# A change to a kernel

A Trainium2 kernel in raw Bass. Each change is traced through the code before it is run; then its result is given, and at the end why.

## The inputs

From the reference program:

~~~python
D_MODEL = 1024
BATCH = 1
SEQ = 512
DEPTH = 2
MLA_HEADS = 8
QK_NOPE_DIM = 64
QK_ROPE_DIM = 32
V_HEAD_DIM = 64
Q_LORA_RANK = 384
KV_LORA_RANK = 256
ROPE_THETA = 10000.0
Q_BLOCK = 128
MLA_WIDTH = MLA_HEADS * V_HEAD_DIM
POOL_WINDOWS = (2, 4, 8, 16)
POOL_GROUP_DIM = 64
POOL_WIDTH = len(POOL_WINDOWS) * POOL_GROUP_DIM
SG_HEADS = 4
SG_HEAD_DIM = 64
SG_WIDTH = SG_HEADS * SG_HEAD_DIM
SG_CHUNK = 128
D_MIX = MLA_WIDTH + POOL_WIDTH + SG_WIDTH
IN_COLS = Q_LORA_RANK + KV_LORA_RANK + QK_ROPE_DIM + POOL_WIDTH + 2 * SG_WIDTH
D_FF = -(-(8 * D_MODEL) // (3 * 256)) * 256
EPS = 1e-6
GRID_W = 64
CTX_LEN = 256
N_EVEN = (DEPTH + 1) // 2
N_ODD = DEPTH // 2
H_A = 4
DK_A = 128
DV_A = 128
H_B = 4
DK_B = 64
DV_B = 128
CONV_W = 3
CHUNK = 32
MIX_W = H_A * DV_A + H_B * DV_B
N_HEADS_C = 8
N_KV_C = 2
GROUP_C = N_HEADS_C // N_KV_C
HEAD_DIM = 128
AXIS_DIM = HEAD_DIM // 2
D_QKV_C = (N_HEADS_C + 2 * N_KV_C) * HEAD_DIM
D_FF_2 = ((8 * D_MODEL // 3 + 255) // 256) * 256
def setup_inputs(seed=0):
    out = dict(first_inputs(seed))
    for name, value in second_inputs(seed + 1).items():
        if name != "x":
            out[name + "_2"] = value
    return out
def setup_inputs(seed=0):
    import zlib
    import numpy as np
    out = dict(_drawn_inputs(seed))
    spreads = {}
    factors = {'q_norm': 8.0,
     'kv_norm': 6.834,
     'norm_g_2': 2.742,
     'hgrn_lb_2': 4.798,
     'ab_out_g_2': 8.0,
     'attn_qk_g_2': 8.0}
    for name, (base, spread) in spreads.items():
        noise = np.random.default_rng([zlib.crc32(name.encode()), seed]).standard_normal(out[name].shape)
        drawn = base * np.exp(spread * noise) if base else spread * noise
        out[name] = __import__('jax').numpy.asarray(drawn.astype(out[name].dtype))
    for name, factor in factors.items():
        out[name] = (out[name] * factor).astype(out[name].dtype)
    return out
~~~

## The kernel

This version passes the check below. Parts that the changes do not touch are left out, as marked.

~~~python
from contextlib import ExitStack, contextmanager
import numpy as np
import concourse.bass as bass
from concourse import mybir
F32 = mybir.dt.float32
F32R = mybir.dt.float32r
I32 = mybir.dt.int32
ALU = mybir.AluOpType
ACT = mybir.ActivationFunctionType
AX = mybir.AxisListType
P = 128
T = 512
TC = 256
D = 1024
KD = D // P
# ... lines 16 to 31 left out
class Tally:
    def __init__(self, known):
        self.known, self.n, self.marks, self.bodies, self.loop = known, {}, {}, {}, {}
    def did(self, engine, *names):
        self.n[engine] = self.n.get(engine, 0) + 1
        self.also(engine, *names)
        return 1
# ... lines 39 to 42 left out
    def at(self, engine, name, i=None):
        marks, bodies = self.known
        if not marks:
            return 1
        n, loop = marks[engine, name]
        if loop is None:
            return n
        body, times = bodies[engine, loop]
        return n + (times - 1 if i is None else i) * body
    def now(self, engine):
        where = self.loop.get(engine)
        n = self.n.get(engine, 0)
# ... lines 55 to 59 left out
    def peeled(self, engine, name):
        start = self.n.get(engine, 0)
# ... lines 62 to 66 left out
    def turns(self, engine, handle, name, times, done=0):
        start = self.n.get(engine, 0)
# ... lines 69 to 72 left out
        body = self.n.get(engine, 0) - start
        self.bodies[engine, name] = (body, times)
        self.n[engine] = start + body * times
def tables():
# ... lines 77 to 125 left out
    at, parts = {}, []
    for name, a in cols.items():
        a = np.ascontiguousarray(a, np.float32)
        at[name] = (sum(x.shape[1] for x in parts), a.shape[1])
        parts.append(a)
    return np.concatenate(parts, axis=1), at
def build(nc, a, out, scratch, known):
    tally = Tally(known)
    did, at, now = tally.did, tally.at, tally.now
    ctx = ExitStack()
    with ctx:
        lowest = (nc.sbuf_base + 31) // 32 * 32
        top = nc.sbuf_base + nc.sbuf_bytes_remaining
        def size(shape):
            return 4 * int(np.prod(shape[1:]))
        def place(name, shape, dtype, offset):
            assert offset + size(shape) <= top, (name, offset, top)
            return nc.alloc_sbuf_tensor_at(name, list(shape), dtype, offset=offset)
        cursor = [lowest]
        def keep(name, shape, dtype=F32):
            t = place(name, shape, dtype, cursor[0])
            cursor[0] += (size(shape) + 31) // 32 * 32
            return t
        def lay(start, *wanted):
            made = []
            for name, shape, dtype in wanted:
                made.append(place(name, shape, dtype, start))
                start += (size(shape) + 31) // 32 * 32
# ... lines 154 to 159 left out
        sq = keep("sq", [P, 2, T])
        ht = keep("ht", [P, 2, T])
        rstd = keep("rstd", [P, T])
# ... lines 163 to 171 left out
        mcols = keep("mcols", [P, 4, 4, KD])
# ... lines 173 to 218 left out
        class Latent:
            def __init__(self):
                N = T
                self.n, self.N, self.sc = "t", N, N // P
                f = lambda name, *shape: (f"t_{name}", [P, *shape], F32)
                fr = lambda name, *shape: (f"t_{name}", [P, *shape], F32R)
# ... lines 225 to 237 left out
                inner = h_region + 14 * 1024
                self.states, logs = [], inner
# ... lines 240 to 246 left out
                self.colA, self.colW, self.colE, self.ktb, self.kw, cs0, cs1, self.dcol, e = lay(
                    inner, f("colA", N // P, 64), f("colW", N // P, 64), f("colE", N // P, 64), f("ktb", 2, N), f("kw", 2, 64),
# ... lines 249 to 257 left out
        class Pass:
            def __init__(self, n, N, start):
                self.n, self.N = n, N
                f = lambda name, *shape: (f"{n}_{name}", [P, *shape], F32)
                fr = lambda name, *shape: (f"{n}_{name}", [P, *shape], F32R)
# ... lines 263 to 265 left out
        class ContextPass:
            def __init__(self):
                N = TC
                self.n, self.N, self.sc, self.ch = "c", N, N // P, N // CHUNK
                f = lambda name, *shape: (f"c_{name}", [P, *shape], F32)
                fr = lambda name, *shape: (f"c_{name}", [P, *shape], F32R)
# ... lines 272 to 280 left out
                self.y, _ = lay(PT_.last, f("y", KD, N))
# ... lines 282 to 294 left out
                self.y2, _ = lay(PT_.last, f("y2", KD, N))
# ... lines 296 to 298 left out
        PT_ = Latent()
        PC = ContextPass()
        gained, _ = lay(ctxend + 24 * 1024, ("gained", [P, 4, T], F32))
        ctxT, _ = lay(PT_.part, ("ctxT", [P, KD, TC], F32))
        ra_wk, rb_em, _ = lay(arena, ("ra_wk", [P, T], F32), ("rb_em", [P, T], F32))
        held = {"ra": ra_wk[0:64, :], "wk": ra_wk[64:128, :], "rb": rb_em[0:64, :], "em": rb_em[64:128, :], "wi": PT_.bg[0:64, :],
                "ig": ht[0:64, 0, :], "lf": ht[0:64, 1, :], "e": sq[0:64, 0, :], "bl": sq[0:64, 1, :], "m": rstd[0:64, :]}
        HEAD_ORDER = (2, 5, 6, 0, 1, 3, 4, 7)
        def out_bank(n, k):
            return G[(k + 2) % 4 if n == "t" else k % 4]
# ... lines 309 to 320 left out
        five_rows = {"t": lay(PT_.five_at, ("t_five", [P, 5, T], F32))[0],
# ... lines 322 to 327 left out
        G = [ctx.enter_context(nc.psum_tensor(f"G{i}", [P, 512], F32)) for i in range(4)]
        pairs = [ctx.enter_context(nc.psum_tensor(name, [P, 1024], F32)) for name in ("SS", "MM")]
        S, M = ([pair[:, 512 * i:512 * i + 512] for i in range(2)] for pair in pairs)
        JOINT = [pair[:, T - TC:T + T] for pair in pairs]
        IN_BANKS = {"b0.n1", "b0.n2", "b1.n1", "t.n1", "t.n2", "m.n1", "m.n2"}
# ... lines 333 to 338 stand in the diff
        OUT = ((G[0], G[1]), (S[0], S[1]), (M[1], G[2]), (G[3], M[0]))
        def sem(name):
            return ctx.enter_context(nc.semaphore(name))
        pe_done, act_done, dve_done = sem("pe_done"), sem("act_done"), sem("dve_done")
# ... lines 343 to 351 left out
        x_out, x_back, ctx_out, ctx_back = sem("x_out"), sem("x_back"), sem("ctx_out"), sem("ctx_back")
# ... lines 353 to 404 left out
        passes = {"c": (0, 0, 1), "t": (1, 0, 0), "k": (2, 1, 1), "m": (3, 1, 0)}
        def shift(p, part):
            _, l, v = passes[p]
# ... lines 408 to 417 left out
        def _(sp):
            def load(c, pieces):
                assert len(pieces) == sum(pieces_of[c])
                n = pieces_of[c][0]
                for part, some in enumerate((pieces[:n], pieces[n:])):
                    if c >= 2:
                        sp.wait_ge(weights_lo, 2 * (c - 2) + (1 if part == 0 and cut_of[c] <= cut_of[c - 2] else 2))
                    for dst, src in some:
                        sp.dma_start(dst, src).then_inc(raw_loaded[c % 2][part], 16)
            def columns(c, w, c0, cols=2 * P):
                view = slot(c, KD, cols)(raw)
                src = w[:, bass.ds(c0, cols)].rearrange("(k p) m -> p k m", p=P)
                return [(view[:, 2 * q:2 * q + 2, :], src[:, 2 * q:2 * q + 2, :]) for q in range(4)]
# ... lines 431 to 446 left out
            def feed_forward(n, w_g, g0, w_u, u0, w_d):
                for q, count in enumerate(QUARTERS):
                    for j in range(count):
# ... lines 450 to 453 left out
                        for s, (w, at0) in enumerate(((w_g, g0), (w_u, u0))):
                            src = w[:, at0 + t * P:at0 + t * P + P].rearrange("(k p) m -> p k m", p=P)
                            pieces += [(view[:, s, 4 * i:4 * i + 4, :], src[:, 4 * i:4 * i + 4, :]) for i in range(2)]
# ... lines 457 to 460 left out
                    for c in range(first[f"{n}.dn{q}"], first[f"{n}.dn{q}"] + (4 if count == 6 else 2)):
# ... lines 462 to 464 left out
                        src = w_d[first_tile[q] * P:first_tile[q + 1] * P, o:o + cols].rearrange("(k p) m -> p k m", p=P)
                        cuts = [count * i // 4 for i in range(5)]
                        load(c, [(view[:, cuts[i]:cuts[i + 1], :], src[:, cuts[i]:cuts[i + 1], :]) for i in range(4)])
                        modulation(c - 1)
            def column(dst, src, loaded=consts_loaded):
                sp.dma_start(dst, src, allow_slow_non_contiguous=True).then_inc(loaded, 16)
            def small_operands_0():
# ... lines 472 to 476 left out
                for v, name in enumerate(("c_2", "c_ctx_2")):
                    src = a[name][0] if name == "c_2" else a[name]
                    column(cvec[:, :, v:v + 1].rearrange("p k o -> p (k o)"), src.rearrange("(k p) -> p k", p=P))
# ... lines 480 to 500 left out
            def first_block_weights(l):
# ... lines 502 to 517 left out
                for n in range(2):
                    c = first[f"b{l}.uq"] + n
                    view = raw[c % 2][:, 0:1536].rearrange("p (k h m) -> p k h m", k=3, h=4)
                    src = a["w_uq"][l].rearrange("(k p) (h m) -> p k h m", p=P, h=NH)[:, :, 4 * n:4 * n + 4, :]
                    load(c, [(view[:, k, :, d:d + m], src[:, k, :, s0:s0 + m])
# ... lines 523 to 525 left out
                src = a["w_ukv"][l].rearrange("(k p) (h t m) -> p t k h m", p=P, h=NH, t=2)
                load(c, [(view[:, t, k], src[:, t, k]) for t in range(2) for k in range(2)])
# ... lines 528 to 645 left out
        def _(act):
            def here():
                return now("act")
# ... lines 649 to 659 left out
            def square(n, k, src, fresh):
# ... lines 661 to 665 left out
                nc.scalar.activation(sq[:, k % 2, 0:src.shape[-1]], src, ACT.Square).then_inc(act_done, did("act", f"{n}.sq{k}"))
            stats_before = [None]
            def root(n, count, width, bank=M[0]):
                if n == "m.n1":
                    act.wait_ge(pe_done, at("pe", f"{n}.sq{KD - 1}"))
                    nc.scalar.activation(rstd[0:1, :], M[0][0:1, :], ACT.Copy).then_inc(act_done, did("act", f"{n}.row"))
# ... lines 672 to 675 left out
                nc.scalar.activation(result, bank[:, 0:count], ACT.Sqrt, bias=eps[:, 0:1], scale=1.0 / width).then_inc(act_done, did("act", f"{n}.root"))
                root_before[0] = f"{n}.bc"
            def root_of_fresh(n):
                act.wait_ge(dve_done, at("dve", f"{n}.n2.var"))
                nc.scalar.activation(ncol[:, 12:16], squared_x[:, int(n == "m"), :], ACT.Sqrt, bias=eps[:, 0:1], scale=1.0 / D)\
                    .then_inc(act_done, did("act", f"{n}.n2.root"))
                root_before[0] = f"{n}.n2.bc"
            root_before = [None]
            def added_square(n, k, src, fresh):
                fresh(k)
# ... lines 686 to 692 stand in the diff
                    dst = sq[:, k % 2, 0:src.shape[-1]]
                nc.scalar.activation(dst, src, ACT.Square).then_inc(act_done, did("act", f"{n}.sq{k}"))
            def stats(n, K, src, fresh, cols=T, k0=0):
                for k in range(k0, K):
                    (added_square if n in ADDED else square)(n, k, src(k), fresh)
# ... lines 698 to 715 left out
            def feed_forward(n, silu=silu, N=T, between=iter(()), last=None):
                for q, count in enumerate(QUARTERS):
# ... lines 718 to 725 left out
                    for k in range(0, KD, 2):
                        if count == 6 or (k % 4 == 2 and not (last and k == 6)):
                            hi(first[f"{n}.dn{q}"] + (k // 2 if count == 6 else k // 4) + 2)
                        if count == 4 and last:
                            for j in EARLY[last[0]].get(k // 2, ()):
# ... lines 731 to 734 left out
            def first_mixing(l):
# ... lines 736 to 808 left out
                def exponents(s):
# ... lines 810 to 812 left out
                    nc.scalar.activation(pm[:, s % 4, :], SCORES[s % 4][:, :], ACT.Exp, bias=smx[:, s % 4, 1:2], scale=MLA_SCALE,
# ... lines 814 to 836 left out
            def context_columns(x_fresh):
# ... lines 838 to 842 left out
                def gate(d, j):
# ... lines 844 to 846 left out
                    nc.scalar.activation(k[:, j, :], G[j][:, 0:N], ACT.Sigmoid, scale=-1.0).then_inc(act_done, did("act", f"c.k{d}.{j}"))
# ... lines 848 to 899 left out
            def context_recurrence():
                ps, N = PC, TC
                ig, lf, mm_, bl, ra, rb, wi, wk, em = (t[0:64, :] for t in ps.rows)
                def decays(z):
# ... lines 904 to 908 left out
                    nc.scalar.activation(e2, e1, ACT.Exp, scale=-1.0).then_inc(act_done, did("act", f"{m}.e2"))
# ... lines 910 to 937 left out
                nc.scalar.activation(em, em, ACT.Exp, scale=-1.0).then_inc(act_done, did("act", "c.expf"))
# ... lines 939 to 944 left out
                nc.scalar.activation(em, mm_, ACT.Exp, scale=-1.0).then_inc(act_done, did("act", "c.em"))
                act.wait_ge(act_done, here())
                for name, dst, src in zip(("rb", "wi", "em"), ps.both, (rb, wi, em)):
                    nc.scalar.activation(dst[0:64, :], src, ACT.Copy).then_inc(act_done, did("act", f"c.{name}.H"))
# ... lines 949 to 962 left out
                for k in range(KD):
                    o = ps.qa[:, k, :] if k < HA else ps.ob[:, k - HA, :]
                    nc.scalar.activation(ps.rs[:, k, :], o, ACT.Square).then_inc(act_done, did("act", f"c.hs{k}"))
# ... lines 966 to 980 left out
            def final_square(k):
# ... lines 982 to 984 left out
                nc.scalar.activation(sq[:, k % 2, :] if k else rstd[:, :], xT[:, k, :], ACT.Square).then_inc(act_done, did("act", f"fin.sqA{k}"))
                nc.scalar.activation(gained[:, 1 + k % 2 if k else 0, :], xT[:, k, :], ACT.Square, scale=g_final[:, k:k + 1])\
                    .then_inc(act_done, did("act", f"fin.sqB{k}"))
            def final_roots():
                root("fin", T // P, D)
                act.wait_ge(dve_done, at("dve", "t.n1.kept"))
                nc.scalar.activation(ncol[:, 12:16], ncol[:, 12:16], ACT.Sqrt, bias=eps[:, 0:1], scale=1.0 / D).then_inc(act_done, did("act", "t.n1.root"))
# ... lines 992 to 1010 left out
            nc.scalar.activation(rstd[:, 8:9], eps[:, 0:1], ACT.Sqrt, bias=eps[:, 0:1], scale=1.0).then_inc(act_done, did("act", "sqrt"))
            for t in range(4):
# ... lines 1013 to 1016 left out
                nc.scalar.activation(spare[:, :, :].rearrange("p a t -> p (a t)"), xin[:, t, :], ACT.Square, accum_out=rstd[:, t:t + 1])\
                    .then_inc(act_done, did("act", f"b0.n1.sq{t}"))
                if t == 3:
                    act.wait_ge(act_done, here())
                    nc.scalar.activation(rstd[:, 4:8], rstd[:, 0:4], ACT.Sqrt, bias=eps[:, 0:1], scale=1.0 / D).then_inc(act_done, did("act", "b0.n1.root"))
# ... lines 1022 to 1048 left out
            def latent_columns():
                ps, n = PT_, "t"
# ... lines 1051 to 1058 left out
                for k in range(KD):
                    added_square("c.y1", k, PC.y[:, k, :], lambda k: act.wait_ge(act_done, at("act", f"c.y{k}")))
                stats_before[0] = "c.y1.sum"
                root("c.y1", TC // P, D)
# ... lines 1063 to 1091 left out
                for d in range(2):
                    for j in range(HA):
                        act.wait_ge(pe_done, at("pe", f"t.af{d}.{j}"))
                        nc.scalar.activation(ps.s[d][:, j, :], G[j][:, :], ACT.Sigmoid, scale=-1.0).then_inc(act_done, did("act", f"t.k{d}.{j}"))
                        if j % 2:
                            hi(c + 15 + 2 * d + j // 2)
                        if d == 0 and j == 1:
# ... lines 1099 to 1101 left out
                            nc.scalar.activation(held["e"], held["e"], ACT.Exp, scale=-1.0).then_inc(act_done, did("act", "t.expf"))
# ... lines 1103 to 1105 left out
                        if d == 1 and j == 1:
                            for way in range(2):
                                act.wait_ge(act_done, at("act", f"t.k{way}.0"))
                                nc.scalar.activation(ps.first_logs[:, way, :], ps.s[way][:, 0, :], ACT.Ln, bias=ones[:, 0:1], scale=lbn[:, way, 0:1])\
                                    .then_inc(act_done, did("act", "t.log0"))
                        if d == 1 and j == 3:
                            act.wait_ge(dve_done, at("dve", "t.wk"))
                            nc.scalar.activation(held["wk"], held["wk"], ACT.Exp).then_inc(act_done, did("act", "t.wk"))
                            nc.scalar.activation(held["em"], held["m"], ACT.Exp, scale=-1.0).then_inc(act_done, did("act", "t.em"))
# ... lines 1115 to 1132 left out
            def latent_recurrence():
                ps = PT_
                def logs(h):
# ... lines 1136 to 1139 left out
                    for d in range(2):
                        nc.scalar.activation(ps.logs_of(h)[:, d, :], ps.s[d][:, h, :], ACT.Ln, bias=ones[:, 0:1], scale=lbn[:, d, h:h + 1])\
                            .then_inc(act_done, did("act", f"t.log{h}"))
                def decays(u):
                    e1, e2 = (ht[:, i, u % 2 * TC:u % 2 * TC + TC] for i in range(2))
                    act.wait_ge(dve_done, at("dve", f"t.A{u}.x"))
                    nc.scalar.activation(e2, e1, ACT.Exp, scale=-1.0).then_inc(act_done, did("act", f"t.A{u}.e2"))
# ... lines 1147 to 1149 left out
                def keys(u):
# ... lines 1151 to 1153 left out
                    nc.scalar.activation(rstd[:, 0:TC], G[2][:, 0:TC], ACT.Copy).then_inc(act_done, did("act", f"t.A{u}.kt"))
# ... lines 1155 to 1173 left out
                for u in range(UNITS + 2):
# ... lines 1175 to 1185 left out
                    if u == HA + 1:
                        act.wait_ge(dve_done, at("dve", "t.h.sums"))
                        nc.scalar.activation(ncol[:, 0:16], ncol[:, 0:16], ACT.Sqrt, bias=eps[:, 0:1], scale=1.0 / P)\
# ... lines 1189 to 1199 left out
            def high_head(k):
# ... lines 1201 to 1203 left out
                gate = PT_.ga[:, k, :] if k < HA else PT_.gb[:, k - HA, :]
                nc.scalar.activation(hH[:, k, :], gate, ACT.Copy).then_inc(act_done, did("act", f"t.m.H{k}"))
            def head_square(k):
# ... lines 1207 to 1209 left out
                nc.scalar.activation(rstd[:, :], PT_.qa[:, k, :], ACT.Square).then_inc(act_done, did("act", f"t.hs{k}"))
            def row_squares(u):
# ... lines 1212 to 1215 left out
                for q in range(2 * half, 2 * half + 2):
                    act.wait_ge(act_done, here())
                    nc.scalar.activation(rstd[:, 0:P], PT_.ways[:, h % 2, q, :], ACT.Square, accum_out=ncol[:, 16 + q:17 + q])\
                        .then_inc(act_done, did("act", f"t.B{u}.sq"))
            def row_root(h):
                act.wait_ge(act_done, here())
                nc.scalar.activation(ncol[:, 20:24], ncol[:, 16:20], ACT.Sqrt, bias=eps[:, 0:1], scale=1.0 / P).then_inc(act_done, did("act", f"t.hr{h}"))
# ... lines 1223 to 1230 left out
            def rows_back():
                act.wait_ge(pe_done, at("pe", f"c.up{FT - 1}"))
                act.dma_start(xT[:, :, :].rearrange("p k t -> p (k t)"), scratch[0]).then_inc(x_back, 16)
                act.dma_start(ctxT[:, :, :].rearrange("p k t -> p (k t)"), scratch[1]).then_inc(ctx_back, 16)
            def ended_square(k):
                if k == 0:
                    act.wait_ge(pe_done, at("pe", stats_before[0]))
                if k >= 6:
                    act.wait_ge(dve_done, at("dve", f"c.y2.ad{k - 5}"))
                act.wait_ge(dve_done, at("dve", f"c.down3.{k}"))
                nc.scalar.activation(HALF_SLOTS[k], PC.y2[:, k, :], ACT.Square).then_inc(act_done, did("act", f"c.y2.sq{k}"))
            def key_values():
# ... lines 1243 to 1272 left out
                nc.scalar.activation(sq[:, 0, :], kc[:, :, :].rearrange("p g t -> p (g t)"), ACT.Square).then_inc(act_done, did("act", "k.nk.sq"))
# ... lines 1274 to 1276 left out
            def projected(n, y, N, K, after=()):
                c = first[f"{n}.o"]
                for k in range(K):
                    act.wait_ge(pe_done, at("pe", f"{n}.o{k}"))
                    nc.scalar.activation(y[:, k, :], out_bank(n, k)[:, 0:N], ACT.Copy).then_inc(act_done, did("act", f"{n}.y{k}"))
                    if n != "c":
                        added_square(f"{n}.y1", k, y[:, k, :], lambda k: act.wait_ge(act_done, at("act", f"{n}.y{k}")))
                        if k == 0:
# ... lines 1285 to 1291 stand in the diff
                    for at_k, then in after:
                        if at_k == k:
                            then()
            def ended(n, y, N, which):
                if which == 1:
                    stats(f"{n}.y1", KD, None, None, N, k0=KD)
# ... lines 1298 to 1310 left out
            projected("c", PC.y, TC, KD, ((3, final_roots), (5, lambda: turned_context(2))))
            rounded("t.n1", KD, hH, f"c.o{KD - 1}", T, shift("t", 0), late=first["t.ab"] + 1)
            turned_context(3)
            act.dma_start(scratch[0], xT[:, :, :].rearrange("p k t -> p (k t)")).then_inc(x_out, 16)
            latent_columns()
# ... lines 1316 to 1323 stand in the diff
            rounded("m.n1", KD, hH, f"t.up{FT - 1}", T, shift("m", 0), late=first["m.qkv"] + 1)
            c = first["m.qkv"]
            turned = lambda g: j_qc[:, g, :] if g < NH else j_kl[:, g - NH, :]
            def head(j):
                g = HEADS[j]
# ... lines 1329 to 1332 left out
            def head_squares(i, b):
# ... lines 1334 to 1339 left out
                nc.scalar.activation(sq[:, b, :], turned(g), ACT.Square).then_inc(act_done, did("act", f"m.nh{g}"))
# ... lines 1341 to 1372 left out
            for s in range(4 * NH + 4):
# ... lines 1374 to 1383 left out
                if s < 4 * NH:
# ... lines 1385 to 1387 left out
                    nc.scalar.activation(j_pm[:, s % 4, :], JOINT[s % 2][:, :], ACT.Exp, bias=jcol[:, s % 4, 3:4], scale=J_SCALE,
                                         accum_out=jcol[:, s % 4, 4:5]).then_inc(act_done, did("act", f"m.exp{s}"))
            projected("m", j_y, T, KD)
# ... lines 1391 to 1393 left out
        def _(dve):
            V = nc.vector
            def here():
                return now("dve")
# ... lines 1398 to 1401 left out
            def added_sums(n, cols=T):
                if n in ADDED:
                    for k in range(6 if n in EARLY else 0, KD - 1):
                        added_sum(n, k, cols)
            def added_sum(n, k, cols=T):
                if k:
                    dve.wait_ge(act_done, at("act", f"{n}.sq{k}"))
                    if k > 1:
                        dve.wait_ge(dve_done, at("dve", f"{n}.ad{k - 1}"))
                    V.tensor_tensor(rstd[:, 0:cols], rstd[:, 0:cols], sq[:, k % 2, 0:cols], ALU.add).then_inc(dve_done, did("dve", f"{n}.ad{k}"))
# ... lines 1412 to 1421 left out
            def norming(n, K, src, gain, H, L, cols=T, shift=None, temp=ht):
# ... lines 1423 to 1430 left out
                for k in range(K):
# ... lines 1432 to 1435 left out
                    V.scalar_tensor_tensor(scaled_rows(n, temp, k, cols), src(k), gain(k), M[1][:, 0:cols], ALU.mult, ALU.mult)\
# ... lines 1437 to 1476 left out
            def feed_forward(n, total, N=T, FH=FH, FL=FL, silu=silu, fresh=False, between=iter(()), last=None):
                for q, count in enumerate(QUARTERS):
# ... lines 1479 to 1490 left out
                    for k in range(KD):
                        if last and count == 4 and k == KD - 2:
                            for j in EARLY[last].get(KD // 2 - 1, ()):
                                added_sum(last, j)
# ... lines 1495 to 1497 left out
                        if fresh and q == 0:
                            V.tensor_scalar(total[:, k, :], bank, 1.0, None, ALU.mult).then_inc(dve_done, did("dve", f"{n}.down{q}.{k}"))
                        else:
                            V.tensor_tensor(total[:, k, :], total[:, k, :], bank, ALU.add).then_inc(dve_done, did("dve", f"{n}.down{q}.{k}"))
# ... lines 1502 to 1506 left out
                        if k % 2:
                            if last and count == 4 and k < KD - 1:
                                for j in EARLY[last].get(k // 2, ()):
                                    added_sum(last, j)
# ... lines 1511 to 1513 left out
            def first_mixing(l):
# ... lines 1515 to 1517 left out
                else:
                    dve.wait_ge(act_done, at("act", "b0.n1.root"))
                    V.reciprocal(ncol[:, 0:4], rstd[:, 4:8]).then_inc(dve_done, did("dve", "b0.n1.rec"))
# ... lines 1521 to 1545 left out
                def windows(k):
                    dve.wait_ge(act_done, at("act", f"{n}.prow{k}"))
                    src = prow[:, k, :]
                    for w, (back, ahead) in enumerate(((1, 0), (1, -1), (2, -2), (4, -4))[:2 * k + 2]):
                        dve.wait_ge(dve_done, here())
                        if w % 2 and w // 2 == k:
                            V.tensor_tensor(pd[64:128, k, :], src[64:128, PAD - back:PAD - back + T], src[64:128, PAD - ahead:PAD - ahead + T], ALU.add)\
# ... lines 1553 to 1557 left out
                        V.tensor_tensor(dst[:, o:o + m], src[:, o - back:o - back + m], src[:, o - ahead:o - ahead + m], ALU.add)\
                            .then_inc(dve_done, did("dve", f"{n}.w{k}{w}"))
                        src = dst
# ... lines 1561 to 1697 left out
            def gain(p, r):
                return lambda k: mcols[:, passes[p][0], r, k:k + 1]
# ... lines 1700 to 1748 left out
            def context_recurrence():
# ... lines 1750 to 1868 left out
                for name, dst, src in zip(("rb", "wi", "em"), ps.both, (rb, wi, em)):
                    dve.wait_ge(act_done, at("act", f"c.{name}.H"))
                    own(V.tensor_tensor(dst[64:128, :], src, dst[0:64, :].bitcast(F32), ALU.subtract), f"{name}.L")
# ... lines 1872 to 1875 left out
                low, ss = rstd[:, 0:N], sq[:, 1, N:2 * N]
# ... lines 1877 to 1964 left out
            for k in range(KD):
# ... lines 1966 to 1968 left out
                if k:
                    added_sum("b0.n2", k - 1)
# ... lines 1971 to 1977 left out
            def final_add(k):
# ... lines 1979 to 1981 left out
                V.tensor_tensor(rstd[:, :], rstd[:, :], sq[:, k % 2, :], ALU.add).then_inc(dve_done, did("dve", f"fin.adA{k}"))
# ... lines 1983 to 2002 left out
            def add_to(n, which, y, x, g, N, k0=0, k1=KD, temp=ht, bank=M[1]):
                for k in range(k0, k1):
# ... lines 2005 to 2007 left out
                    if n == "c" and which == 1:
                        dve.wait_ge(act_done, at("act", f"ctx.{4 + k // 2}"))
                    if k == 0 and (n, which) in back:
                        dve.wait_ge(back[n, which], 16)
# ... lines 2012 to 2038 stand in the diff
                def update(k):
                    V.scalar_tensor_tensor(ht[:, k % 2, :], y[:, k, :], gy(k), M[1][:, :], ALU.mult, ALU.mult).then_inc(dve_done, did("dve", f"{n}.d1.{k}"))
                def rest(k):
                    dve.wait_ge(act_done, at("act", f"{n}.n2.H{k}"))
                    V.scalar_tensor_tensor(hL[:, k, :], scaled_rows(f"{n}.n2", ht, k, T), sh(k), hH[:, k, :].bitcast(F32), ALU.add, ALU.subtract)\
                        .then_inc(dve_done, did("dve", f"{n}.n2.L{k}"))
                roots(f"{n}.y1")
                dve.wait_ge(pe_done, at("pe", f"{n}.y1.sums"))
# ... lines 2047 to 2056 left out
                dve.wait_ge(pe_done, at("pe", f"{n}.y1.bc"))
# ... lines 2058 to 2066 left out
                    V.scalar_tensor_tensor(scaled_rows(f"{n}.n2", ht, k, T), x[:, k, :], gx(k), S[0][:, :], ALU.mult, ALU.mult).then_inc(dve_done, did("dve", f"{n}.n2.h{k}"))
                    if k + 2 < KD:
                        update(k + 2)
                    if k >= 1:
                        rest(k - 1)
# ... lines 2072 to 2078 stand in the diff
                    added_sums("m.y2")
                    roots("m.y2")
                    for t in range(4):
                        for half in range(2):
                            dve.wait_ge(pe_done, at("pe", f"out.{t}{half}"))
# ... lines 2084 to 2086 left out
                else:
                    added(n, 2, ps.y2, x, gain(p, 3), N)
            def own(ins, name):
                return ins.then_inc(dve_done, did("dve", f"t.{name}"))
            def latent_columns():
                ps, N, nsc = PT_, T, PT_.sc
# ... lines 2093 to 2100 left out
                added_sums("c.y1", TC)
                tokens(ps.va, "ai", 0)
                roots("c.y1", TC)
                tokens(ps.va, "ai", 1)
                dve.wait_ge(pe_done, at("pe", "c.y1.bc"))
                add_to("c", 1, PC.y, ctxT, gain("c", 1), TC)
# ... lines 2107 to 2110 left out
                normed("c.n2", KD, lambda k: ctxT[:, k, :], gain("c", 2), PC.nH, PC.nL, TC, shift("c", 3))
# ... lines 2112 to 2131 left out
            def gate_rows():
                N, nsc = T, PT_.sc
# ... lines 2134 to 2164 left out
            def context_feed_forward(between):
                ps, total = PC, PC.y2
                for q, count in enumerate(QUARTERS):
# ... lines 2168 to 2177 left out
                    for k in range(0, KD, 2):
# ... lines 2179 to 2181 left out
                        if q == 0:
                            V.tensor_scalar(total[:, k:k + 2, :], bank, 1.0, None, ALU.mult)\
                                .then_inc(dve_done, did("dve", f"c.down{q}.{k}", f"c.down{q}.{k + 1}"))
                        else:
                            V.tensor_tensor(total[:, k:k + 2, :], total[:, k:k + 2, :], bank, ALU.add)\
# ... lines 2187 to 2190 left out
            def latent_recurrence():
                ps, nch = PT_, TC // CHUNK
# ... lines 2193 to 2268 left out
                N, nsc = T, PT_.sc
# ... lines 2270 to 2273 left out
                for name, dst, src in (("colA", ps.colA, S[1][:, 0:TC]), ("colW", ps.colW, S[0][:, TC:2 * TC]), ("colE", ps.colE, S[0][:, 0:TC])):
                    own(V.tensor_copy(dst[:, :, :].rearrange("p q c -> p (q c)"), src), name)
# ... lines 2276 to 2358 left out
            def low_head(k):
                gate = PT_.ga[:, k, :] if k < HA else PT_.gb[:, k - HA, :]
                dve.wait_ge(act_done, at("act", f"t.m.H{k}"))
                own(V.tensor_tensor(hL[:, k, :], gate, hH[:, k, :].bitcast(F32), ALU.subtract), f"m.L{k}")
            def head_gate(k):
                gate = PT_.ga[:, k, :]
                dve.wait_ge(dve_done, here())
                own(V.scalar_tensor_tensor(gate, PT_.qa[:, k, :], g_ab[:, k:k + 1], gate, ALU.mult, ALU.mult), f"hg{k}")
# ... lines 2367 to 2386 left out
            def ended_sum(k):
                dve.wait_ge(act_done, at("act", f"c.y2.sq{k}"))
                if k > 1:
                    dve.wait_ge(dve_done, at("dve", f"c.y2.ad{k - 1}"))
                V.tensor_tensor(HALF_SLOTS[0], HALF_SLOTS[0], HALF_SLOTS[k], ALU.add).then_inc(dve_done, did("dve", f"c.y2.ad{k}"))
# ... lines 2392 to 2500 left out
            def last_gains():
                for k in range(KD):
                    yield
                    V.tensor_scalar(gdiag[:, k, :], ident[:, :], gain("m", 3)(k), None, ALU.mult).then_inc(dve_done, did("dve", f"gdiag{k}"))
            second_half(PM, xT, "m", j_y, last_gains())
        @block.tensor
        def _(pe):
# ... lines 2508 to 2570 left out
            def added_columns(n, K, cols=T):
                pe.wait_ge(dve_done, at("dve", f"{n}.ad{K - 2}"))
# ... lines 2573 to 3145 left out
            def latent_recurrence():
                ps, nch = PT_, TC // CHUNK
# ... lines 3148 to 3162 left out
                def pairs_a(u):
# ... lines 3164 to 3167 left out
                    for c in range(nch):
                        r = CHUNK * (c % 4)
                        last = mm(banks[c % 4][:, c // 4 * P:c // 4 * P + P], rstd[r:r + CHUNK, c // 4 * P:c // 4 * P + P],
# ... lines 3171 to 3264 left out
            def turned_head(h):
                pe.wait_ge(dve_done, at("dve", f"t.hw{h}"))
                pe.wait_ge(dve_done, at("dve", SCORE_READERS[SCORE_READERS.index(f"t.h{HA + h}") - 1] if h < HA - 1 else SCORE_READERS[-1]))
                for q in range(4):
                    last = nc.tensor.transpose(S[1][:, q * P:q * P + P], PT_.ways[:, h % 2, q, :], ident[:, :])
                last.then_inc(pe_done, did("pe", f"t.turned{h}"))
            def head_sum(k, read):
# ... lines 3272 to 3274 left out
                for t in range(4):
                    o = HEAD_COLS + 4 * k + t
                    last = mm(S[0][:, o:o + 1], rstd[:, t * P:t * P + P], ones[:, 0:1], start=True, stop=True)
                last.then_inc(pe_done, did("pe", f"t.hs{k}"))
            def gate_product():
                pe.wait_ge(act_done, at("act", "t.bg"))
                mm(S[0][:, :], gates[0:16, :], PT_.bg[0:16, :], start=True, stop=True).then_inc(pe_done, did("pe", "t.gates"))
            def ended_columns():
                pe.wait_ge(dve_done, at("dve", stats_before[0]))
                pe.wait_ge(dve_done, at("dve", f"c.y2.ad{KD - 1}"))
# ... lines 3285 to 3329 left out
            def last_out(n, c):
                k, view = KD - 1, blocks(2 * P)(1)
                for q in range(KD):
                    for j, (x, y) in enumerate(((WH, hH), (WH, hL), (WL, hH))):
                        last = mm(out_bank(n, k)[:, :], view(x[c % 2], q), y[:, q, :], start=(q == 0 and j == 0), stop=(q == KD - 1 and j == 2))
                    if q == KD - 2:
                        if stats_before[0]:
                            pe.wait_ge(dve_done, at("dve", stats_before[0]))
                        pe.wait_ge(dve_done, at("dve", f"{n}.y1.ad{KD - 2}"))
                        column_of(M[0], 0, rstd, True, False)
                        pe.wait_ge(dve_done, at("dve", f"{n}.y1.cad{KD - 2}"))
                        column_of(S[1], 4, five_rows[n][:, 2, :], True, False)
                        pe.wait_ge(dve_done, at("dve", f"{n}.y1.bad{KD - 2}"))
                        column_of(S[1], 0, five_rows[n][:, 3, :], False, False)
                last.then_inc(pe_done, did("pe", f"{n}.o{k}"))
            def fresh_columns(n):
                keep_busy(f"{n}.y1", 4)
                pe.wait_ge(act_done, at("act", f"{n}.y1.sq{KD - 1}"))
                column_of(M[0], 0, sq[:, (KD - 1) % 2, :], False, True).then_inc(pe_done, did("pe", f"{n}.y1.sum"))
                pe.wait_ge(dve_done, at("dve", f"{n}.y1.b{KD - 1}"))
                column_of(S[1], 0, five_rows[n][:, 4, :], False, False)
                pe.wait_ge(act_done, at("act", f"{n}.y1.c{KD - 1}"))
                column_of(S[1], 4, five_rows[n][:, (KD - 1) % 2, :], False, True).then_inc(pe_done, did("pe", f"{n}.y1.sums"))
                pe.wait_ge(dve_done, at("dve", f"{n}.y1.rec"))
                to_all(M[1][:, :], 0).then_inc(pe_done, did("pe", f"{n}.y1.bc"))
# ... lines 3355 to 3358 left out
            def project_out(n, N, after=()):
                c = first[f"{n}.o"]
                if n != "m":
                    chunk(c)
                    opening(f"{n}.m", KD, [(out_bank(n, b)[:, 0:N], weights_of(c, blocks(2 * P)(b)), features(hH, hL, N), f"{n}.o{b}") for b in range(2)])
                    tally.also("pe", f"used.{c}")
                for k in range(2, KD):
                    c = first[f"{n}.o"] + k // 2
                    if k % 2 == 0:
                        chunk(c)
                    if n == "t" and k == 2:
# ... lines 3370 to 3375 stand in the diff
                        three(out_bank(n, k)[:, 0:N], KD, weights_of(c, blocks(2 * P)(k % 2)), features(hH, hL, N)).then_inc(pe_done, did("pe", f"{n}.o{k}"))
                    if k % 2 == 1:
                        tally.also("pe", f"used.{c}")
                    for at_k, then in after:
                        if at_k == k:
# ... lines 3381 to 3390 left out
            def final_sums():
                pe.wait_ge(dve_done, at("dve", f"c.h{KD - 1}"))
                pe.wait_ge(dve_done, at("dve", f"fin.adB{KD - 2}"))
                for i, total in enumerate((rstd, gained[:, 0, :])):
                    for t in range(4):
                        mm(M[0][:, 4 * i + t:4 * i + t + 1], total[:, t * P:t * P + P], ones[:, 0:1], start=(i == 0 and t == 0), stop=False)
# ... lines 3397 to 3408 left out
            columns(PT_, hH, hL, "t.n1", (), ((0, lambda: context_again(3)), (2, lambda: feature_sums("c.y1", KD, TC)), (3, lambda: spread_roots("c.y1", TC)),
# ... lines 3410 to 3413 left out
            second_half(PT_, key_values())
# ... lines 3415 to 3553 left out
def kernel(**inputs):
    import concourse.bacc as bacc
    from concourse.bass_utils import run_bass_kernel_spmd
    table, at = tables()
    arrays = {f"{name}_in": np.ascontiguousarray(inputs[name]) for name in _INS}
    arrays["tables_in"] = table
    def program(known):
        nc = bacc.Bacc("TRN2", target_bir_lowering=False, num_devices=1)
        a = {name[:-3]: nc.dram_tensor(name, x.shape, mybir.dt.from_np(x.dtype), kind="ExternalInput").ap()
# ... lines 3563 to 3571 left out
~~~

## The check

Each version is built for the chip and then run in the instruction-level simulator with its race detector on. The run must end, and the outputs must be finite and agree with the reference within bounds. A version can fail by a data race, a semaphore race, a deadlock, NaN or inf, wrong values, a read of memory that it has not written, or a refusal by the build. The simulator fills memory that was never written with NaN and refuses most reads of bytes that still belong to an earlier tile. The race detector takes semaphore waits and drains, with what follows from them, as order. Queue order serves between TensorE's matmuls and transposes, except in the row-tile case below; on another engine it does not order a compute instruction's write after an earlier compute instruction's read, whatever the distance. It also counts as data races, when nothing orders them, two engines on one PSUM bank and 32-partition quadrant, reads included; two matmuls from different row tiles of one tiling mode into one bank and quadrant; and two Pool instructions in which different Q7 cores both read or both write the same 16 partitions, the cores being counted from each operand's start partition. A wait on an engine's compute instruction covers its earlier compute instructions. Most reads of SBUF or PSUM bytes last written under another tensor's name are refused, padding included.

## Change 1, to the kernel above

~~~diff
--- before.py
+++ after.py
@@ -333,6 +333,7 @@
         def scaled_rows(n, temp, k, cols):
             return (S[1], M[0])[k % 2][:, 0:cols] if n in IN_BANKS else temp[:, k % 2, 0:cols]
         SCORES = (*S, *M)
+        RUNNING = {"t.y1": M[1], "m.y1": M[1]}
         def turned_bank(i):
             return G[(i + 2) % 3]
         HALF_SLOTS = (rstd[:, 0:TC], sq[:, 0, 0:TC], sq[:, 0, TC:T], sq[:, 1, 0:TC], sq[:, 1, TC:T], rstd[:, TC:T], sq[:, 0, 0:TC], sq[:, 0, TC:T])
@@ -686,7 +687,7 @@
                 if k == 0:
                     if stats_before[0]:
                         act.wait_ge(pe_done, at("pe", stats_before[0]))
-                    dst = rstd[:, 0:src.shape[-1]]
+                    dst = RUNNING[n][:, :] if n in RUNNING else rstd[:, 0:src.shape[-1]]
                 else:
                     if k >= 3:
                         act.wait_ge(dve_done, at("dve", f"{n}.ad{k - 2}"))
@@ -1285,7 +1286,7 @@
                             act.wait_ge(dve_done, at("dve", f"{n}.cols"))
                         if k >= 3:
                             act.wait_ge(dve_done, at("dve", f"{n}.y1.cad{k - 2}"))
-                        nc.scalar.activation(five_rows[n][:, k % 2 if k else 2, :], y[:, k, :], ACT.Square, scale=mcols[:, passes[n][0], 1, k:k + 1])\
+                        nc.scalar.activation(five_rows[n][:, k % 2, :] if k else S[0][:, :], y[:, k, :], ACT.Square, scale=mcols[:, passes[n][0], 1, k:k + 1])\
                             .then_inc(act_done, did("act", f"{n}.y1.c{k}"))
                     if k % 2 and k < KD - 1:
                         hi(c + 2 + k // 2)
@@ -1316,8 +1317,9 @@
             recurrence = latent_recurrence()
             next(recurrence)
             context_feed_forward(recurrence)
+            rows_back()
             latent_heads()
-            projected("t", PT_.y, T, KD, ((1, rows_back),))
+            projected("t", PT_.y, T, KD)
             ended("t", PT_.y, T, 1)
             second_half(PT_, xT, key_values())
             stats("m.n1", KD, lambda k: xT[:, k, :], lambda k: act.wait_ge(dve_done, at("dve", f"t.x2.{k}")))
@@ -2012,27 +2014,23 @@
                     dve.wait_ge(dve_done, here())
                     V.tensor_tensor(x[:, k, :], x[:, k, :], temp[:, k % 2, 0:N], ALU.add).then_inc(dve_done, did("dve", f"{n}.x{which}.{k}"))
             back = {("c", 2): ctx_back}
-            def crossed_sums(n, y, x, k):
-                total, product = five_rows[n][:, 3, :], five_rows[n][:, 4, :]
-                if k == 0 and n == "t":
-                    dve.wait_ge(x_back, 16)
-                dve.wait_ge(act_done, at("act", f"{n}.y{k}"))
-                dve.wait_ge(dve_done, here())
-                V.scalar_tensor_tensor(product if k else total, x[:, k, :], gain(n, 1)(k), y[:, k, :], ALU.mult, ALU.mult).then_inc(dve_done, did("dve", f"{n}.y1.b{k}"))
-                if 0 < k < KD - 1:
+            def fresh_sums(n, x):
+                product = five_rows[n][:, 4, :]
+                for k in range(KD):
+                    inner = 0 < k < KD - 1
+                    if k == 0 and n == "t":
+                        dve.wait_ge(x_back, 16)
+                    dve.wait_ge(act_done, at("act", f"{n}.y{k}"))
                     dve.wait_ge(dve_done, here())
-                    V.tensor_tensor(total, total, product, ALU.add).then_inc(dve_done, did("dve", f"{n}.y1.bad{k}"))
-            def fresh_sums(n, y, x):
-                for k in range(KD):
-                    if k < KD - 1:
-                        added_sum(f"{n}.y1", k)
-                    if 0 < k < KD - 1:
+                    V.scalar_tensor_tensor(product if k else M[0][:, :], x[:, k, :], gain(n, 1)(k), out_bank(n, k)[:, :], ALU.mult, ALU.mult)\
+                        .then_inc(dve_done, did("dve", f"{n}.y1.b{k}"))
+                    if inner:
+                        dve.wait_ge(act_done, at("act", f"{n}.y1.sq{k}"))
+                        V.tensor_tensor(M[1][:, :] if k < KD - 2 else rstd[:, :], M[1][:, :], sq[:, k % 2, :], ALU.add).then_inc(dve_done, did("dve", f"{n}.y1.ad{k}"))
+                        dve.wait_ge(dve_done, here())
+                        V.tensor_tensor(M[0][:, :] if k < KD - 2 else five_rows[n][:, 3, :], M[0][:, :], product, ALU.add).then_inc(dve_done, did("dve", f"{n}.y1.bad{k}"))
                         dve.wait_ge(act_done, at("act", f"{n}.y1.c{k}"))
-                        if k > 1:
-                            dve.wait_ge(dve_done, at("dve", f"{n}.y1.cad{k - 1}"))
-                        V.tensor_tensor(five_rows[n][:, 2, :], five_rows[n][:, 2, :], five_rows[n][:, k % 2, :], ALU.add).then_inc(dve_done, did("dve", f"{n}.y1.cad{k}"))
-                    for b in ({3: (0, 1), 4: (2, 3), 5: (4, 5), 6: (6,), 7: (7,)}.get(k, ()) if n == "t" else (k,)):
-                        crossed_sums(n, y, x, b)
+                        V.tensor_tensor(S[0][:, :] if k < KD - 2 else five_rows[n][:, 2, :], S[0][:, :], five_rows[n][:, k % 2, :], ALU.add).then_inc(dve_done, did("dve", f"{n}.y1.cad{k}"))
             def fresh_normed(n, y, x):
                 r, crossed, gained_sums, both = ncol[:, 0:4], S[1][:, 0:4], S[1][:, 4:8], ncol[:, 4:8]
                 gy, gx, sh = gain(n, 1), gain(n, 2), shift(n, 3)
@@ -2072,7 +2070,7 @@
                 rest(KD - 1)
             def second_half(ps, x, p, y1, between=iter(())):
                 n, N = ps.n, ps.N
-                fresh_sums(n, y1, x)
+                fresh_sums(n, x)
                 fresh_normed(n, y1, x)
                 feed_forward(n, ps.y2, N, ps.FH, ps.FL, ps.silu, fresh=True, between=between, last=f"{n}.y2")
                 if n == "m":
@@ -3370,6 +3368,8 @@
                         pe.wait_ge(dve_done, at("dve", f"c.down3.{KD - 1}"))
                     if k >= 4:
                         pe.wait_ge(act_done, at("act", f"{n}.y{k - 4}"))
+                        if n != "c":
+                            pe.wait_ge(dve_done, at("dve", f"{n}.y1.b{k - 4}"))
                     if n != "c" and k == KD - 1:
                         last_out(n, c)
                     else:
~~~

### Trace

1. The diff, in order.
- `RUNNING` maps "t.y1" and "m.y1" to PSUM bank `M[1]`.
- `added_square`, k = 0: destination becomes `M[1]` instead of `rstd` for those names.
- `projected`: the gained square at k = 0 goes to `S[0]` instead of `five_rows[n][:, 2, :]`.
- `rows_back()` moves ahead of `latent_heads()` and leaves `projected("t", ...)`; it touches `xT`, `ctxT`, `x_back`, `ctx_back`.
- `crossed_sums` is dropped. `fresh_sums(n, x)` keeps three running sums in `M[1]`, `M[0]`, `S[0]`, reads `out_bank(n, k)` instead of `y`, and puts its last partial sums in `rstd`, `five_rows` 3 and `five_rows` 2.
- `second_half` calls it with the new signature.
- `project_out` gains a wait on `y1.b{k - 4}` for n other than "c".

2. Operand legality. The b product reads `x` (SBUF), a `[P, 1]` gain and one G bank. Each addition reads one PSUM bank and one SBUF tensor. The Trainium skill's PSUM page allows VectorE one tensor input from PSUM, and fp32 writes. The Activation writes into `M[1]` and `S[0]` are fp32 as well. No operand here is illegal.

3. G banks: can VectorE's new read meet ScalarE or TensorE? `dve.wait_ge(act_done, at("act", f"{n}.y{k}"))` orders it after ScalarE's copy of the same bank. For "t", k = 0 uses G[2] and k = 4 uses G[2] again; TensorE at k = 4 waits for `y0` and `b0`. For k = 7 the waits on `y3` and `b3` stand before the branch to `last_out`. The G banks are ordered.

4. Could the added wait close a cycle? TensorE's o4 needs b0; b0 needs y0, hence o0, and for "t" also `x_back`. `rows_back` is issued on the Activation queue ahead of `projected`, behind a wait on `c.up{FT-1}`, which is earlier TensorE work. At k = 6, o6 needs b2, which follows the VectorE items of k = 1; those need sq1 and c1, which follow o1. No cycle shows.

5. `rows_back` moved. Its wait is `act.wait_ge(pe_done, at("pe", f"c.up{FT - 1}"))`, while formerly the Activation queue had also passed `t.o1`. Do the heads still use the bytes under `xT` or `ctxT`? The placements of `PT_.part`, `PT_.ways` and `xT` are left out, so the printed lines do not decide this.

6. `fresh_sums`, first trips. k = 0: b0 writes `M[0]`; no addition. k = 1: waits for y1 and for VectorE's own b0; b1 writes `product`; after sq1 (which covers sq0) ad1 does `M[1] += sq[:, 1]`; `here()` then covers b1, and bad1 does `M[0] += product`; after c1 (covering c0 into `S[0]`) cad1 does `S[0] += five_rows 1`. k = 2 repeats it: its `here()` before b2 covers bad1's read of `product` and the previous sums. ScalarE's sq3 waits for ad1 and its c3 for cad1, so the alternating SBUF slots are protected.

7. Last trips. k = 6 is inner and `k < KD - 2` is false. The order on VectorE is: b6 into `product`; ad6 reads `M[1]`, writes `rstd`; `dve.wait_ge(dve_done, here())`; bad6 reads `M[0]`, writes `five_rows` 3; a wait for c6; cad6 reads `S[0]`, writes `five_rows` 2. k = 7 issues only b7 into `product`, after `here()`. All three sums therefore reach SBUF under the names that TensorE reads.

8. TensorE's consumers in `last_out`, at q = 6:
`pe.wait_ge(dve_done, at("dve", f"{n}.y1.ad{KD - 2}"))`
`column_of(M[0], 0, rstd, True, False)`
`pe.wait_ge(dve_done, at("dve", f"{n}.y1.cad{KD - 2}"))`
`column_of(S[1], 4, five_rows[n][:, 2, :], True, False)`
Question: is the bank that the first of these writes free after ad6? The first call targets `M[0]`, which now holds the running b sum. Its last reader is bad6, which comes after ad6 on VectorE and starts only once `here()` has seen ad6 complete. A wait on ad6 covers earlier VectorE instructions, not the later bad6.

9. Could another wait close it? The waits before this call in `last_out` are the `stats_before[0]` wait and, at k = 7, `y3` and `b3`. `b3` precedes bad6. A `stats_before` name later than bad6 on VectorE and outside `fresh_sums` would have to lie in `fresh_normed` or beyond, which itself needs `{n}.y1.sums` from TensorE after `last_out`; such a wait would hang, so it likely names earlier work. The waits for `cad6` and `bad6` come only after the `M[0]` matmuls have been issued. Nothing printed orders those matmuls after bad6.

10. Effect. Once ad6's increment is seen, TensorE writes columns of `M[0]` while bad6 reads all 512 columns of `M[0]` across 128 partitions. The Trainium skill's PSUM page calls TensorE writing a bank and quadrant while VectorE reads it a collision, which the hardware does not arbitrate. Even without overlap in time, the four column results could replace partial b sums before they are read. Before the change the b sum lived in `five_rows` 3, so the wait on ad6 was enough for `M[0]`; its accumulation there is what the change adds.

11. Remaining places. `S[1]` is written after cad6, which follows bad6, and no running sum lives in it. `M[1]` is next written by `to_all` after `y1.rec`, far later than ad6. In `fresh_columns`, `five_rows` 4 is read after b7. First use of `M[1]`, `M[0]` and `S[0]` by earlier readers depends partly on lines left out.

12. Weighing. The G-bank reads and the SBUF slots are ordered. The unordered pair is bad6's read of `M[0]` against TensorE's column write of `M[0]`, in "t" and again in "m"; it exists on every schedule because no semaphore links the two. The race detector should report it before the distorted sum reaches an output comparison. The move of `rows_back` is a lesser, undecided risk of the same kind. The forecast is a data race.

Verdict before the run: it fails with a data race (chance of passing: 5 in 100).

### Result

The version failed with a data race.

~~~text
PsumBankConflict: PSUM bank conflict (core 0): PE WRITE(MM) and the earlier DVE READ(MM) both use PSUM bank 6, partitions 0-31, and nothing orders them: the earlier instruction is DVE instruction #2100 and engine PE is only synchronized with DVE instructions through #2099.
Prior Instruction I-11287 : DVE TensorTensor wait:S[dve_done]>=2099 out=[dt.float32@t_five_245_set+1536:[[2560, 128], [1, 512]]] in=[dt.float32@MM_set:[[1024, 128], [1, 512]], dt.float32@t_five_245_set+2048:[[2560, 128], [1, 512]]] op=AluOpType.add  update:S[dve_done]++1
Current Instruction I-24467 :  PE Matmult wait:S[dve_done]>=2099 out=[dt.float32@MM_set:[[1024, 128], [1, 1]]] in=[dt.float32@ones_64_set:[[128, 128], [1, 1]], dt.float32@rstd_60_set:[[512, 128], [1, 128]]] start_tensor_calc=True stop_tensor_calc=False tile_size=(128, 128) tile_position=(0, 0) 
~~~

## Trying a fix

Steps 8 to 10 found this fault. DVE instruction #2100 is `bad6`, reading `M[0]` (bank 6, start of `MM_set`) after its own wait for 2099. The PE Matmult from `rstd_60_set` into `MM_set` waits only for 2099, which is `ad6`.

~~~diff
--- before.py
+++ after.py
@@ -3334,5 +3334,5 @@
                         if stats_before[0]:
                             pe.wait_ge(dve_done, at("dve", stats_before[0]))
-                        pe.wait_ge(dve_done, at("dve", f"{n}.y1.ad{KD - 2}"))
+                        pe.wait_ge(dve_done, at("dve", f"{n}.y1.bad{KD - 2}"))
                         column_of(M[0], 0, rstd, True, False)
                         pe.wait_ge(dve_done, at("dve", f"{n}.y1.cad{KD - 2}"))
~~~

The wait on `bad6` also covers `ad6`, so `rstd` is ready and the last read of `M[0]` is over, in both "t" and "m". It needs only work up to `o6`, and the `cad6` wait at the same place already reached further, so no cycle arises and no count changes. What remains is a hidden fault in left-out lines: the bank that `keep_busy` writes, earlier users of the running-sum banks in "m", and the moved `rows_back`. Chance of passing: 77 in 100.

The patched version passed the check.

The pass confirms that waiting for `bad6` orders its read of `M[0]` before the column write; the patched version was not run on a chip. The patch cures the fault and gives up only an overlap that was never safe. The later wait for `bad{KD - 2}` is redundant, and was so already in change 1, because the wait for `cad{KD - 2}` before it covers `bad6`. No other printed place needs mending.

## Why change 1 failed

The deciding rule, from the task's check and the Trainium skill's PSUM page, is that two engines on one bank and quadrant need an order, and a wait on an engine's compute instruction covers its earlier compute instructions, not later ones. The same column write stands in the passing kernel, where the b sum lived in `five_rows` 3, so bad6 did not read `M[0]`. A chip would be harmed if the accesses overlap; that is not run.

The trace in hindsight. Step 8 decided it, and the run bore it out. Step 9 rightly finds no other closing wait.

Step 5 on the moved `rows_back` rested on left-out placements. The patched version keeps that move and passed, so the simulator objected to nothing there; this settles nothing about a chip. The same holds for the first use of `M[1]`, `M[0]` and `S[0]` in step 11. The message names only the "t" pair; the "m" pair of step 12 follows from the shared code, but the failing version stopped before reaching it. The four columns of step 10 rest on the body of `column_of`, which is left out.

To carry over. When a running sum moves into a PSUM bank that another engine later writes, check that the writer is ordered after the sum's last access in that bank and quadrant, by a wait on that access or on anything that follows from it, and not only after the producer of its own operand.
